# A change to a kernel

A Trainium2 kernel in raw Bass. Each change is traced through the code before it is run; then its result is given, and at the end why.

## The inputs

From the reference program:

~~~python
D_MODEL = 1024
BATCH = 1
SEQ = 256
DEPTH = 2
DEC_BATCH = 8
DEC_SEQ = 1
PAST_LEN = 2048
PAGE_SIZE = 128
N_MIXERS = 2
N_A_LAYERS = (DEPTH + 1) // 2
N_B_LAYERS = DEPTH // 2
CHUNK = 128
GMLP_WIDTH = D_MODEL
GMLP_GROUPS = 8
GMLP_GROUP_DIM = GMLP_WIDTH // GMLP_GROUPS
CONV_WIDTH = 31
CONV_STATE = CONV_WIDTH - 1
N_MEM = 256
XATTN_HEADS = 4
XATTN_HEAD_DIM = D_MODEL // XATTN_HEADS
FFN_DIM = 2816
N_EXPERTS = 8
TOP_K = 2
EXPERT_DIM = 3584
RMS_EPS = 1e-6
LN_EPS = 1e-5
kernel_name = "hybrid_gmlp_conformer_xattn_moe_step"
_drawn_inputs = setup_inputs
def setup_inputs(seed: int = 0) -> dict:
    key = jax.random.key(seed)
    ks = iter(jax.random.split(key, 40))
    def nrm(shape, scale):
        return jax.random.normal(next(ks), shape, jnp.float32) * scale
    def gain(shape):
        return 1.0 + nrm(shape, 0.05)
    d = D_MODEL
    return {
        "x_prompt": nrm((BATCH, SEQ, d), 1.0),
        "x_sample": nrm((DEC_BATCH, DEC_SEQ, d), 1.0),
        "mem_prompt": nrm((BATCH, N_MEM, d), 1.0),
        "cache_mem_k": nrm((DEPTH, DEC_BATCH, N_MEM, XATTN_HEADS, XATTN_HEAD_DIM), 1.0),
        "cache_mem_v": nrm((DEPTH, DEC_BATCH, N_MEM, XATTN_HEADS, XATTN_HEAD_DIM), 1.0),
        "state_conv": nrm((N_B_LAYERS, DEC_BATCH, CONV_STATE, d), 0.5),
        "norm_mix": gain((DEPTH, d)),
        "norm_xattn": gain((DEPTH, d)),
        "norm_ffn": gain((DEPTH, d)),
        "norm_mem": gain((DEPTH, d)),
        "norm_final": gain((d,)),
        "w_xq": nrm((DEPTH, d, d), d ** -0.5),
        "w_xk": nrm((DEPTH, d, d), d ** -0.5),
        "w_xv": nrm((DEPTH, d, d), d ** -0.5),
        "w_xo": nrm((DEPTH, d, d), d ** -0.5),
        "a_w_in": nrm((N_A_LAYERS, d, 2 * GMLP_WIDTH), d ** -0.5),
        "a_ln_g": gain((N_A_LAYERS, GMLP_WIDTH)),
        "a_ln_b": nrm((N_A_LAYERS, GMLP_WIDTH), 0.02),
        "a_w_s": nrm((N_A_LAYERS, GMLP_GROUPS, CHUNK, CHUNK), CHUNK ** -0.5),
        "a_b_s": 1.0 + nrm((N_A_LAYERS, GMLP_GROUPS, CHUNK), 0.1),
        "a_w_out": nrm((N_A_LAYERS, GMLP_WIDTH, d), GMLP_WIDTH ** -0.5),
        "b_w_pw1": nrm((N_B_LAYERS, d, 2 * d), d ** -0.5),
        "b_w_dw": nrm((N_B_LAYERS, CONV_WIDTH, d), CONV_WIDTH ** -0.5),
        "b_b_dw": nrm((N_B_LAYERS, d), 0.02),
        "b_ln_g": gain((N_B_LAYERS, d)),
        "b_ln_b": nrm((N_B_LAYERS, d), 0.02),
        "b_w_pw2": nrm((N_B_LAYERS, d, d), d ** -0.5),
        "ffn_w_gate": nrm((N_A_LAYERS, d, FFN_DIM), d ** -0.5),
        "ffn_w_up": nrm((N_A_LAYERS, d, FFN_DIM), d ** -0.5),
        "ffn_w_down": nrm((N_A_LAYERS, FFN_DIM, d), FFN_DIM ** -0.5),
        "moe_w_router": nrm((N_B_LAYERS, d, N_EXPERTS), d ** -0.5),
        "moe_w_gate": nrm((N_B_LAYERS, N_EXPERTS, d, EXPERT_DIM), d ** -0.5),
        "moe_w_up": nrm((N_B_LAYERS, N_EXPERTS, d, EXPERT_DIM), d ** -0.5),
        "moe_w_down": nrm((N_B_LAYERS, N_EXPERTS, EXPERT_DIM, d), EXPERT_DIM ** -0.5),
    }
def setup_inputs(seed=0):
    import zlib
    import numpy as np
    out = dict(_drawn_inputs(seed))
    spreads = {}
    factors = {'norm_xattn': 2.901, 'a_ln_b': 2.883}
    for name, (base, spread) in spreads.items():
        noise = np.random.default_rng([zlib.crc32(name.encode()), seed]).standard_normal(out[name].shape)
        drawn = base * np.exp(spread * noise) if base else spread * noise
        out[name] = __import__('jax').numpy.asarray(drawn.astype(out[name].dtype))
    for name, factor in factors.items():
        out[name] = (out[name] * factor).astype(out[name].dtype)
    return out
~~~

## The kernel

This version passes the check below. Parts that the changes do not touch are left out, as marked.

~~~python
from contextlib import ExitStack
import concourse.bass as bass
from concourse import mybir
F32 = mybir.dt.float32
F32R = mybir.dt.float32r
I32 = mybir.dt.int32
ALU = mybir.AluOpType
ACT = mybir.ActivationFunctionType
AX = mybir.AxisListType
P = 128
D = 1024
KT = D // P
TP = 256
TS = 8
T = TP + TS
MEM = 256
HEADS = 4
HD = D // HEADS
# ... lines 19 to 27 left out
SCALE = float(HD) ** -0.5
RAW = 6
SPLIT = 3
PIECE = 2048
PC = 256
(V_MIX, V_XATT, V_FFN, V_MEM, V_ALNG, V_ALNB, V_BDW, V_BLNG, V_BLNB, V_DW) = (0, 2, 4, 6, 8, 9, 10, 11, 12, 13)
NV = V_DW + TAPS
# ... lines 35 to 57 left out
EC = 512
CH = EDIM // EC
CAP = 128
def dense_pieces():
    out, first = [], {}
    def add(stage, weight, col, k0=0, nk=KT, opens=True, closes=True):
        first.setdefault(stage, len(out))
        out.append((weight, k0, nk, col, opens, closes))
    def whole(stage, weight, cols, base=0):
# ... lines 67 to 94 left out
PIECES, GROUP, FIRST = dense_pieces()
ND = len(PIECES)
assert ND % RAW == 0 and ND % SPLIT == 0
EP = []
# ... lines 99 to 104 left out
assert NE % RAW == 0 and NE % SPLIT == 0
OPEN = 4
TURN = [(0, p) for p in range(OPEN, NE - 2)] + [(1, p) for p in range(OPEN)] + [(0, NE - 2), (0, NE - 1)]
# ... lines 108 to 113 stand in the diff
        ("o_t", 4), ("s_o", 2), ("os_t", 1)]
for _name, _count in (
# ... lines 116 to 122 stand in the diff
def job_no(name, j=0):
    kind = name[:-1]
    if kind == "q_bc" and j >= 12:
        return AUX["q_bd" + name[-1]] + j - 12
    if kind == "scores":
        return AUX[("scores_l", "scores_r")[j // 2] + name[-1]] + j % 2
    return AUX[name] + j
# ... lines 130 to 136 stand in the diff
    def __call__(self, ins):
        self.count += 1
        return ins.then_inc(self.chain, 1)
    def settle(self, lag=0):
        self.until(self.count - lag)
# ... lines 142 to 145 left out
def build_step(nc, ctx, a, out):
    place = [-(-nc.sbuf_base // 32) * 32]
    def at(name, shape, dt, off=None):
        size = 4
        for n in shape[1:]:
            size *= n
        if off is None:
            off = place[0]
            place[0] += -(-size // 32) * 32
        assert off % 32 == 0 and off + size <= nc.sbuf_usable_end, (name, off + size, nc.sbuf_usable_end)
        return nc.alloc_sbuf_tensor_at(name, shape, dt, offset=off)
    def sem(name):
        return ctx.enter_context(nc.semaphore(name))
# ... lines 159 to 161 left out
    vecs = at("vecs", [P, KT, NV], F32)
    ident = at("ident", [P, P], F32)
    ones = at("ones", [P, P], F32)
# ... lines 165 to 169 left out
    small = at("small", [P, 48], F32)
# ... lines 171 to 177 left out
    sq = at("sq", [P, KT, T], F32)
    c_off = place[0]
# ... lines 180 to 221 left out
    junk = at("junk", [P, 3, D], F32, e_off)
    yl = at("yl", [P, 3, 2, D], F32, e_off)
    frow = at("frow", [P, D], F32, b_off + 12288)
    ytok = at("ytok", [P, 3, D], F32, e_off + 24576)
# ... lines 226 to 229 left out
    iota = at("iota", [P, CAP], F32, e_off + 45120)
    tri = at("tri", [P, P], F32, e_off + 45632)
    xeh = at("xeh", [P, KT, 2 * CAP], F32R, b_off + 16896)
    xel = at("xel", [P, KT, 2 * CAP], F32R, b_off + 25344)
    xg = at("xg", [CAP, D], F32, c_off)
    hTh = at("hTh", [P, 2, EC], F32R, c_off + 4096)
    hTl = at("hTl", [P, 2, EC], F32R, c_off + 8192)
    oeh = at("oeh", [CAP, D], F32R, c_off + 12288)
# ... lines 238 to 243 stand in the diff
    tok = at("tok", [P, 8], F32, stat_off + 2048)
    slots = at("slots", [CAP, 2, 4], I32, stat_off + 2080)
    xinv = at("xinv", [CAP, 2], F32, stat_off + 2112)
# ... lines 247 to 249 left out
    bank = [nc.alloc_psum_tensor(f"bank{i}", [P, 512], F32) for i in range(8)]
    eps_r, eps_l = small[:, 0:1], small[:, 1:2]
    ws0, bs0 = small[:, 8:16], bsb[:, :, 0]
    order8 = small[:, 24:32]
    landed = [sem(f"raw{i}_landed") for i in range(RAW)]
    hi_done, lo_done, piece_done, tile0_done = sem("hi_done"), sem("lo_done"), sem("piece_done"), sem("tile0_done")
    evac = [sem(f"bank{i}_evac") for i in range(4)]
    aux_ready = sem("aux_ready")
    aux_free = [sem(f"aux{i}_free") for i in range(4)]
    act_own, dve_own, pool_own = sem("act_own"), sem("dve_own"), sem("pool_own")
    x_done, xn_done, xh_done, xoh_done, osh_done, mh_done, m_done, sq_done = (
        sem(n) for n in ("x_done", "xn_done", "xh_done", "xoh_done", "osh_done", "mh_done", "m_done", "sq_done"))
    consts, ld_x, ld_rows, ld_ws, ld_misc, ld_state, ld_wr, ld_grow = (
        sem(n) for n in ("consts", "ld_x", "ld_rows", "ld_ws", "ld_misc", "ld_state", "ld_wr", "ld_grow"))
    ld_mem = [sem(f"ld_mem{m}") for m in range(2)]
    kv_in = [sem(f"kv{i}_in") for i in range(3)]
    mem_sum, mem_root, mem_n, ws_masked, kst_out, vm_out, stored, eps_set = (
        sem(n) for n in ("mem_sum", "mem_root", "mem_n", "ws_masked", "kst_out", "vm_out", "stored", "eps_set"))
    ah_done, a_done, lnsq_done, lnv_done, conv_done, nmax_done, p_done, snmax_done, sp_done, vused, pad_done = (
        sem(n) for n in ("ah_done", "a_done", "lnsq_done", "lnv_done", "conv_done", "nmax_done", "p_done", "snmax_done",
                         "sp_done", "vused", "pad_done"))
    gate_gap, gate_exp, mask_done, flag_ready, moe_const = (
        sem(n) for n in ("gate_gap", "gate_exp", "mask_done", "flag_ready", "moe_const"))
    t_ready, xt_ready, idx_ready, sca_ready, prep_ready = (
        sem(n) for n in ("t_ready", "xt_ready", "idx_ready", "sca_ready", "prep_ready"))
    tok_stored, xn_ready, xg_in, idx_done, ot_done, scattered, ot_free, zeroed, yl_in, part_added = (
        sem(n) for n in ("tok_stored", "xn_ready", "xg_in", "idx_done", "ot_done", "scattered", "ot_free", "zeroed", "yl_in",
                         "part_added"))
# ... lines 278 to 284 stand in the diff
    gate_done, af_done, glu_done, diag_done, diag_used = (
        sem(n) for n in ("gate_done", "af_done", "glu_done", "diag_done", "diag_used"))
    y_stored, taps_done = sem("y_stored"), sem("taps_done")
    fin_start, fin_sum, fin_root, fin_done = (sem(n) for n in ("fin_start", "fin_sum", "fin_root", "fin_done"))
# ... lines 289 to 297 left out
    moe = {"g": a["moe_w_gate"].rearrange("o e (t p) n -> p (o e t) n", p=P),
           "u": a["moe_w_up"].rearrange("o e (t p) n -> p (o e t) n", p=P),
           "d": a["moe_w_down"].rearrange("o e (t p) n -> p (o e t) n", p=P)}
    def moe_source(e, p):
        kind, c, half = EP[p]
# ... lines 303 to 330 left out
    def job_out(name, j=0):
        n = job_no(name, j)
        return aux_free[n % 4], n // 4 + 1
    def job_bank(name, j=0):
        return bank[4 + job_no(name, j) % 4]
# ... lines 336 to 389 left out
    def _(pool):
        own = Own(pool, pool_own)
# ... lines 392 to 448 left out
        for half in range(2):
            src = a["state_conv"][0, 4 * half:4 * half + 4].rearrange("s j d -> (s j) d")
# ... lines 451 to 468 left out
        pool.dma_start(grow[:, :], a["norm_final"].rearrange("(o d) -> o d", o=1).to_broadcast([P, D])).then_inc(ld_grow, 16)
# ... lines 470 to 476 left out
        own.settle()
        pool.affine_select(out=tri[:, :], in_=tri[:, :], compare_op=ALU.is_gt, fill=0.0, base=0,
# ... lines 479 to 486 stand in the diff
            pool.wait_ge(ot_done, 2 + 2 * (7 * ps + e + 1))
            pool.indirect_dma_start(parts_dram, bass.IndirectOffsetOnAxis(slots[:, e % 2, 1:2], 0), ot[:, :],
# ... lines 489 to 495 left out
        def run_pass(ps):
            if ps > 0:
# ... lines 498 to 500 left out
                for t in range(2):
                    pool.dma_start(parts_rows(parts_dram)[:, t, :, :], yl[:, t, :, :]).then_inc(zeroed, 16)
# ... lines 503 to 524 stand in the diff
        most = pool.value_load(flag[0:1, 0:1])
        with pool.If(most > CAP):
            for ps in range(1, 3):
                run_pass(ps)
    @block.tensor
    def _(pe):
        def aux(name, j=0):
            n = job_no(name, j)
            if n >= 4:
                pe.wait_ge(aux_free[n % 4], n // 4)
            return bank[4 + n % 4]
        def product(stage, count, hi, lo, ready=None, tokens_stationary=False, start=0, post=None):
            for n in range(FIRST[stage] + start, FIRST[stage] + start + count):
                _, k0, nk, _, opens, closes = PIECES[n]
                g = GROUP[n]
                pe.wait_ge(lo_done, n + 1)
                for o in range(2):
# ... lines 542 to 544 left out
                    for k in range(nk):
# ... lines 546 to 549 left out
                        first, last = opens and k == 0, closes and k == nk - 1
# ... lines 551 to 556 left out
                        else:
                            x_hi, x_lo = hi[:, k0 + k, :], lo[:, k0 + k, :]
                            y = bank[b][:, 0:hi.shape[2]]
                            cols = slice(o * P, (o + 1) * P)
# ... lines 561 to 568 left out
        def channel_sum(job, src, waits, order=range(KT)):
# ... lines 570 to 760 left out
        for j in range(4):
            y = aux("c_tok", j)
            for kk in range(4):
# ... lines 764 to 766 left out
                else:
                    mm = turn(y[0:TS, kk * P:(kk + 1) * P], se[:, k, :, STATE], P)
            mm.then_inc(aux_ready, 1)
# ... lines 770 to 778 stand in the diff
                    mm = turn(y[0:n_rows, kk * P:(kk + 1) * P], hT[:, k, tt * P:tt * P + n_rows], P)
                mm.then_inc(aux_ready, 1)
        E1 = EXPERTS + 1
        def logits(y, first, last):
            for k in range(first, last):
                pe.wait_ge(*residual_out("o1", 4, k))
                for tt, n_rows in TT:
                    mm = pe.matmul(y[0:n_rows, tt * 16:tt * 16 + EXPERTS], hT[:, k, tt * P:tt * P + n_rows], wr[:, k, :],
# ... lines 787 to 799 stand in the diff
        y = aux("pos", 0)
        for tt, n_rows in TT:
# ... lines 802 to 808 left out
        for tt, n_rows in TT:
            mm = pe.matmul(y[:, 0:E1], ones[0:n_rows, :], chosen[0:n_rows, tt, :], start=(tt == 0), stop=(tt == 2))
        mm.then_inc(aux_ready, 1)
        G, U, ACC, TB, XB = (bank[0], bank[2]), (bank[1], bank[3]), (bank[4], bank[5]), bank[6], bank[7]
        def indices(ps, e, first=False):
            pe.wait_ge(sf_built, 8 * ps + e + 1)
            if not first:
                pe.wait_ge(xel_done, 2 * (8 * ps + e))
            for tt, n_rows in TT:
                mm = pe.matmul(XB[:, 0:3], sf[0:n_rows, tt, :],
                               val[0:n_rows, tt, :, :].rearrange("p e v -> p (e v)")[:, bass.ds(3 * e, 3)],
# ... lines 820 to 831 stand in the diff
            pe.wait_ge(xel_done, 2 * (8 * ps + 8))
            for tt, n_rows in TT:
                pe.matmul(XB[:, tt * P:tt * P + n_rows], sf[0:n_rows, tt, :], ident[0:n_rows, 0:n_rows], is_transpose=True,
# ... lines 835 to 845 left out
        def piece(ps, e, i, de, p, slot, last=False):
            kind, c, half = EP[p]
# ... lines 848 to 853 stand in the diff
                transposes(ps, x, CH - 1, (7 * xs + CH - 1) % 2)
            if kind == "u" and half == 1 and de == 0 and not opens:
                if last and c == 1:
                    prepare(ps)
                if not last and c == 2:
                    indices(ps, e + 1)
                if not last and c in (4, 5):
                    tokens_turned(ps, e + 1, c - 4)
# ... lines 862 to 868 stand in the diff
                    pe.wait_ge(h_done, chunk(ps, x, c) - 1)
                else:
# ... lines 871 to 881 stand in the diff
                    starts, stops = c == 0 and k == 0, c == CH - 1 and k == 3
                else:
                    rows_of = slice(xs * CAP, (xs + 1) * CAP)
                    x_hi, x_lo = xeh[:, 4 * half + k, rows_of], xel[:, 4 * half + k, rows_of]
                    starts, stops = half == 0 and k == 0, half == 1 and k == 3
                pe.matmul(y[:, :], x_hi, w_hi, start=starts, stop=False)
                pe.matmul(y[:, :], x_hi, w_lo, start=False, stop=False)
                mm = pe.matmul(y[:, :], x_lo, w_hi, start=False, stop=stops)
            mm.then_inc(piece_done, 1)
# ... lines 891 to 893 left out
        def last_expert(ps):
# ... lines 895 to 897 left out
            for j, dst in enumerate((XB, TB, ACC[0], ACC[1], G[1], U[1])):
# ... lines 899 to 902 left out
                cols = slice(half * 512, (half + 1) * 512)
                pe.matmul(dst[0:n_rows, :], st[:, tt * P:tt * P + n_rows], oeh[:, cols], start=True, stop=False)
                pe.matmul(dst[0:n_rows, :], st[:, tt * P:tt * P + n_rows], oel[:, cols], start=False,
                          stop=True).then_inc(sca_ready, 1)
        def run_pass(ps):
# ... lines 908 to 918 stand in the diff
            else:
                with pe.Fori(0, EXPERTS // 2 - 1) as q:
# ... lines 921 to 928 stand in the diff
        most = pe.value_load(flag[0:1, 0:1])
        with pe.If(most > CAP):
# ... lines 931 to 934 left out
    def _(act):
        own = Own(act, act_own)
        def width(n):
            return PIECES[n][2] * PC if n < ND else PIECE
        def split(n):
            act.wait_ge(landed[n % RAW], 16 * (n // RAW + 1))
            if n >= SPLIT:
                act.wait_ge(piece_done, n - SPLIT + 1)
            w = width(n)
            act.activation(whi[:, n % SPLIT, 0:w], raw[:, n % RAW, 0:w], ACT.Copy).then_inc(hi_done, 1)
# ... lines 945 to 951 left out
        def job_copy(name, j, dst, rows_=P, cols=512):
            act.wait_ge(aux_ready, job_no(name, j) + 1)
            act.activation(dst, job_bank(name, j)[0:rows_, 0:cols], ACT.Copy).then_inc(job_out(name, j)[0], 1)
# ... lines 955 to 957 left out
        def feed(tag, row=None):
            for k in range(KT):
                act.wait_ge(xn_done, XN[tag] + k + 1)
                scale = 1.0 if row is None else vecs[:, k, row:row + 1]
# ... lines 962 to 1155 left out
        for k in range(KT + 1):
            if k < KT:
                act.wait_ge(lnx_done, k + 1)
                act.activation(sq[:, k, :], cv[:, k, :], ACT.Silu, bias=vecs[:, k, V_BLNB:V_BLNB + 1],
                               scale=vecs[:, k, V_BLNG:V_BLNG + 1]).then_inc(xn_done, 1)
            if k > 0:
                act.wait_ge(xn_done, XN["conv"] + k)
                act.activation(xh[:, k - 1, :], sq[:, k - 1, :], ACT.Copy).then_inc(xh_done, 1)
        for j in range(4):
            if j < 2:
                job_copy("c_tok", j, c_out[:, j * 512:(j + 1) * 512], STATE)
            else:
                job_copy("c_tok", j, cs_out[:, (j - 2) * 512:(j - 1) * 512], TS)
# ... lines 1169 to 1186 stand in the diff
        def split_moe(ps, e, i):
            n = OPEN + i
            act.wait_ge(landed[n % RAW], 16 * (ND // RAW + ps * (EXPERTS * NE // RAW) + e * (NE // RAW) + n // RAW + 1))
            act.wait_ge(piece_done, place_no(ps, e, i) - SPLIT + 1)
            act.activation(whi[:, n % SPLIT, :], raw[:, n % RAW, :], ACT.Copy).then_inc(hi_done, 1)
        def tokens_hi(ps, e, half, slot, src=XB):
# ... lines 1193 to 1198 stand in the diff
        def piece(ps, e, i, de, p, slot, last=False):
            kind, c, half = EP[p]
            x, xs = e + de, (slot + de) % 2
            side = (7 * xs + c) % 2
            opens = i < 0 and c == 0
            if kind == "g" and half == 1:
                act.wait_ge(piece_done, place_no(ps, e, i) + 1)
                act.activation(hb[:, side, :], G[side][:, :], ACT.Silu).then_inc(silu_done, 1)
            if kind == "u" and half == 0 and not opens:
                h_hi(ps, x, c - 1, 1 - side)
            if last and kind == "d" and c == CH - 2 and half == 0:
                h_hi(ps, x, CH - 1, (7 * xs + CH - 1) % 2)
            if kind == "g" and half == 0 and de == 0 and not opens and not last and c in (5, 6):
                tokens_hi(ps, e + 1, c - 5, 1 - slot)
            if not last or i + SPLIT < len(LAST_TURN):
                split_moe(ps, e, i + SPLIT)
        def expert(ps, e, slot):
# ... lines 1216 to 1219 left out
            for half in range(2):
                act.activation(ot[:, half * 512:(half + 1) * 512], ACC[half][:, :], ACT.Copy).then_inc(ot_done, 1)
        def last_expert(ps):
            e = EXPERTS - 1
            for i, (de, p) in enumerate(LAST_TURN):
                piece(ps, e, i, de, p, e % 2, last=True)
            act.activation(small[:, 46:47], small[:, 45:46], ACT.Sqrt)
            act.wait_ge(prep_done, ps + 1)
            act.wait_ge(ot_free, 7 * ps + e + 1)
            for half in range(2):
                act.wait_ge(piece_done, place_no(ps, e, len(LAST_TURN)) - 1 + half)
                act.activation(oeh[:, half * 512:(half + 1) * 512], ACC[half][:, :], ACT.Copy, scale=gr[:, 0:1])\
                    .then_inc(oeh_done, 1)
        def run_pass(ps):
# ... lines 1234 to 1241 stand in the diff
                for e in range(EXPERTS - 1):
                    expert(ps, e, e % 2)
# ... lines 1244 to 1248 left out
        def finish(added):
            for tt, n_rows in enumerate(ROWS):
                act.wait_ge(y_added, added + 4 + tt)
                act.activation(junk[0:n_rows, tt, :], ytok[0:n_rows, tt, :], ACT.Square,
                               accum_out=small[0:n_rows, 32 + tt:33 + tt]).then_inc(fin_sum, 1)
                act.wait_ge(fin_sum, tt + 1)
                act.activation(small[0:n_rows, 36 + tt:37 + tt], small[0:n_rows, 32 + tt:33 + tt], ACT.Sqrt,
                               bias=eps_r[0:n_rows, :], scale=1.0 / D).then_inc(fin_root, 1)
# ... lines 1257 to 1270 left out
    def _(dve):
        own = Own(dve, dve_own)
        def width(n):
            return PIECES[n][2] * PC if n < ND else PIECE
        def split(n):
            dve.wait_ge(hi_done, n + 1)
            w = width(n)
            dve.tensor_tensor(wlo[:, n % SPLIT, 0:w], raw[:, n % RAW, 0:w], whi[:, n % SPLIT, 0:w].bitcast(F32),
                              ALU.subtract).then_inc(lo_done, 1)
# ... lines 1280 to 1286 left out
        def job_copy(name, j, dst, rows_=P, cols=512):
            dve.wait_ge(aux_ready, job_no(name, j) + 1)
            dve.tensor_copy(dst, job_bank(name, j)[0:rows_, 0:cols]).then_inc(job_out(name, j)[0], 1)
        def to_sbuf(dst, base):
            def post(n):
                for o in range(2):
                    dve.wait_ge(*tile_ready(n, o))
                    f = (PIECES[n][3] - base) // P + o
                    dve.tensor_copy(dst[:, f, :], piece_bank(n, o)[:, 0:dst.shape[2]]).then_inc(tile_out(n, o)[0], 1)
            return post
        def add_residual(n):
# ... lines 1298 to 1302 left out
            for o in range(2):
                dve.wait_ge(*tile_ready(n, o))
# ... lines 1305 to 1311 stand in the diff
                    own(dve.tensor_tensor(sq[:, 0:2, :], sq[:, 0:2, :], sq[:, 2:4, :], ALU.add))
        def last_square():
            own(dve.tensor_tensor(sq[:, 6:8, :], hT[:, 6:8, :], hT[:, 6:8, :], ALU.mult))
            own.settle(1)
            own(dve.tensor_tensor(sq[:, 0:2, :], sq[:, 0:2, :], sq[:, 4:6, :], ALU.add))
            own.settle()
            own(dve.tensor_tensor(sq[:, 0:2, :], sq[:, 0:2, :], sq[:, 6:8, :], ALU.add))
            fold()
        def fold():
            own.settle()
            dve.tensor_tensor(sq[:, 0, :], sq[:, 0, :], sq[:, 1, :], ALU.add).then_inc(sq_done, 1)
        def residual_lo(row, tag):
            for k in range(KT):
                dve.wait_ge(xh_done, FEED[tag] + k + 1)
                dve.scalar_tensor_tensor(out=xl[:, k, :], in0=hT[:, k, :], scalar=vecs[:, k, row:row + 1],
                                         in1=xh[:, k, :].bitcast(F32), op0=ALU.mult, op1=ALU.subtract).then_inc(x_done, 1)
# ... lines 1328 to 1344 left out
        def feed_lo(tag, row=None):
            for k in range(KT):
                dve.wait_ge(xh_done, FEED[tag] + k + 1)
                hi = xh[:, k, :].bitcast(F32)
                if row is None:
                    ins = dve.tensor_tensor(xl[:, k, :], sq[:, k, :], hi, ALU.subtract)
# ... lines 1351 to 1641 left out
        for k in range(KT):
            dve.tensor_tensor(cv[:, k, :], cv[:, k, :], stat[:, 2, :], ALU.mult).then_inc(lnx_done, 1)
        feed_lo("conv")
# ... lines 1645 to 1654 stand in the diff
        dve.tensor_copy(rt[0:TS, 3, 2, 0:E], y[0:TS, 32:32 + E]).then_inc(job_out("route")[0], 1)
        dve.wait_ge(*job_out("route"))
        own.settle()
# ... lines 1658 to 1672 left out
        top1, top2, best = rt[:, 10, :, 0:1], rt[:, 11, :, 0:1], rt[:, 9, :, 0:1]
        sel1, sel2, L2 = rt[:, 5, :, 0:E], rt[:, 8, :, 0:E], rt[:, 6, :, 0:E]
        first_of_largest(L, top1, rt[:, 4, :, 0:E], best, sel1)
        own(dve.scalar_tensor_tensor(out=L2, in0=sel1, scalar=-3.0e38, in1=L, op0=ALU.mult, op1=ALU.add))
        own.settle()
        first_of_largest(L2, top2, rt[:, 4, :, 0:E], best, sel2)
# ... lines 1679 to 1703 stand in the diff
            dve.wait_ge(hi_done, place_no(ps, e, i) + 1)
            dve.tensor_tensor(wlo[:, n % SPLIT, :], raw[:, n % RAW, :], whi[:, n % SPLIT, :].bitcast(F32),
                              ALU.subtract).then_inc(lo_done, 1)
        def build_sf(column):
            for tt, n_rows in enumerate(ROWS):
                ins = dve.tensor_scalar(sf[0:n_rows, tt, :], iota[0:n_rows, :], rt[0:n_rows, 2, tt, bass.ds(column, 1)],
                                        rt[0:n_rows, 0, tt, bass.ds(column, 1)], ALU.is_equal, ALU.mult)
            ins.then_inc(sf_built, 1)
        def slots_out(ps, e, slot, first=False):
            dve.wait_ge(idx_ready, 8 * ps + e + 1)
            if not first:
                dve.wait_ge(ot_free, 7 * ps + e)
            dve.tensor_copy(slots[:, slot, 0:1], XB[:, 0:1])
# ... lines 1717 to 1723 stand in the diff
                dve.scalar_tensor_tensor(out=xg[:, cols], in0=xg[:, cols], scalar=xinv[:, slot:slot + 1], in1=frow[:, cols],
                                         op0=ALU.mult, op1=ALU.mult).then_inc(xn_ready, 1)
        def tokens_lo(ps, e, half, slot, src=XB):
            dve.wait_ge(xeh_done, 2 * (8 * ps + e) + half + 1)
# ... lines 1728 to 1733 stand in the diff
            dve.tensor_copy(gr[:, 0:1], XB[:, 272:273]).then_inc(prep_done, 1)
        def h_lo(ps, e, c, side):
# ... lines 1736 to 1743 stand in the diff
            gexp, den, w1, w2 = rt[:, 13, :, 0:1], rt[:, 14, :, 0:1], rt[:, 15, :, 0:1], rt[:, 15, :, 1:2]
            own(dve.tensor_scalar(den, gexp, 1.0, None, ALU.add))
            own.settle()
            own(dve.reciprocal(w1, den))
            own.settle()
            own(dve.tensor_tensor(w2, gexp, w1, ALU.mult))
            own(dve.tensor_tensor(sel1, sel1, wide(w1), ALU.mult))
            own.settle()
            own(dve.tensor_tensor(sel2, sel2, wide(w2), ALU.mult))
            own.settle()
            own(dve.tensor_tensor(rt[:, 1, :, 0:E], sel1, sel2, ALU.add))
            own.settle()
# ... lines 1756 to 1763 left out
        def piece(ps, e, i, de, p, slot, last=False):
            kind, c, half = EP[p]
            x, xs = e + de, (slot + de) % 2
            side = (7 * xs + c) % 2
            opens = i < 0 and c == 0
            if kind == "u" and half == 0 and not opens:
                h_lo(ps, x, c - 1, 1 - side)
            if kind == "u" and half == 1:
                dve.wait_ge(silu_done, chunk(ps, x, c) + 1)
                dve.wait_ge(piece_done, place_no(ps, e, i) + 1)
                dve.tensor_tensor(hb[:, side, :], hb[:, side, :], U[side][:, :], ALU.mult).then_inc(h_done, 1)
            if last and kind == "d" and c == CH - 2 and half == 0:
                h_lo(ps, x, CH - 1, (7 * xs + CH - 1) % 2)
            if kind == "g" and half == 0 and de == 0 and not opens:
                if last:
                    if c == 2:
                        take_prepared(ps)
                    if c in (3, 4, 5):
                        parts_added(ps, c - 3)
                elif c == 1:
                    build_sf(e + 1)
                elif c == 3:
                    slots_out(ps, e + 1, 1 - slot)
                elif c == 4:
                    tokens_normed(ps, e + 1, 1 - slot)
                elif c in (5, 6):
                    tokens_lo(ps, e + 1, c - 5, 1 - slot)
            if not last or i + SPLIT < len(LAST_TURN):
                split_moe(ps, e, i + SPLIT)
# ... lines 1793 to 1795 left out
        def last_expert(ps):
# ... lines 1797 to 1805 left out
            for j, src in enumerate((XB, TB, ACC[0], ACC[1], G[1], U[1])):
# ... lines 1807 to 1809 left out
                dve.tensor_tensor(y, y, src[0:ROWS[tt], :], ALU.add).then_inc(y_added, 1)
        def run_pass(ps):
            if not (isinstance(ps, int) and ps == 0):
                dve.wait_ge(y_added, 6 * ps)
                dve.tensor_scalar(rt[:, 2, :, :], rt[:, 2, :, :], float(-CAP), None, ALU.add).then_inc(pos_moved, 1)
                dve.tensor_scalar(val[:, :, :, 1], val[:, :, :, 1], float(CAP), None, ALU.add).then_inc(pos_moved, 1)
                dve.wait_ge(pos_moved, 2 * ps)
                for n in range(SPLIT):
                    split_moe(ps, 0, n - OPEN)
            else:
# ... lines 1820 to 1835 stand in the diff
            else:
                with dve.Fori(0, EXPERTS // 2 - 1) as q:
                    expert(ps, 2 * q, 0)
# ... lines 1839 to 1857 left out
        own.count, own.waited = chain
# ... lines 1859 to 1884 left out
~~~

## The check

Each version is built for the chip and then run in the instruction-level simulator with its race detector on. The run must end, and the outputs must be finite and agree with the reference within bounds. A version can fail by a data race, a semaphore race, a deadlock, NaN or inf, wrong values, a read of memory that it has not written, or a refusal by the build. The simulator fills memory that was never written with NaN and refuses most reads of bytes that still belong to an earlier tile. The race detector takes semaphore waits and drains, with what follows from them, as order. Queue order serves between TensorE's matmuls and transposes, except in the row-tile case below; on another engine it does not order a compute instruction's write after an earlier compute instruction's read, whatever the distance. It also counts as data races, when nothing orders them, two engines on one PSUM bank and 32-partition quadrant, reads included; two matmuls from different row tiles of one tiling mode into one bank and quadrant; and two Pool instructions in which different Q7 cores both read or both write the same 16 partitions, the cores being counted from each operand's start partition. A wait on an engine's compute instruction covers its earlier compute instructions. Most reads of SBUF or PSUM bytes last written under another tensor's name are refused, padding included.

## Change 1, to the kernel above

~~~diff
--- before.py
+++ after.py
@@ -108,6 +108,7 @@
 LAST_TURN = [(0, p) for p in range(OPEN, NE)]
 PAIRS = 2 * T
 ROWS = (P, P, TS)
+TURNED = ((("ya", 0), ("ya", 1), ("ya", 2)), (("yb", 0), ("yb", 1), ("yc", 0)))
 SCATTER = ((0, 0), (1, 0), (2, 0), (0, 1), (1, 1), (2, 1))
 AUX, _n = {}, 0
 _ATT = [("rms_xatt", 1), ("q_bc", 12), ("scores_l", 2), ("q_bd", 4), ("scores_r", 2), ("s_t", 1), ("p_t", 4), ("ps_t", 1),
@@ -116,7 +117,7 @@
     [("vec", 1), ("mem_t", 4), ("x_t", 8), ("ws_t", 2), ("ws_0", 1), ("rms_mix0", 1), ("k_tok0", 4), ("ln_a0", 1), ("ln_b0", 1),
      ("v_smp", 2), ("v_tok", 4), ("mixed", 4)] + [(n + "0", c) for n, c in _ATT]
     + [("rms_ffn0", 1), ("rms_mix1", 1), ("state_t", 4), ("pconv", len(PE_CONV)), ("ln_a1", 1), ("k_tok1", 4), ("ln_b1", 1), ("c_tok", 4)]
-    + [(n + "1", c) for n, c in _ATT] + [("ya", 3), ("route", 1), ("yb", 3), ("pos", 2)]
+    + [(n + "1", c) for n, c in _ATT] + [("ya", 3), ("route", 1), ("yb", 2), ("tsum", 1), ("yc", 1), ("pos", 2)]
 ):
     AUX[_name] = _n
     _n += _count
@@ -130,7 +131,7 @@
 XW = {n: 8 * i for i, n in enumerate(["mix0", "mixed", "xatt0", "att0", "ffn0", "mix1", "mem1", "conv", "xatt1", "att1"])}
 FEED = {n: 8 * i for i, n in enumerate(["mix0", "mixed", "xatt0", "ffn0", "mix1", "conv", "xatt1"])}
 XN = {n: 8 * i for i, n in enumerate(["mix0", "mixed", "conv"])}
-SQ = {n: i + 1 for i, n in enumerate(["mix0", "in_v", "xatt0", "ffn0", "mix1", "xatt1"])}
+SQ = {n: i + 1 for i, n in enumerate(["mix0", "in_v", "xatt0", "ffn0", "mix1", "xatt1", "moe"])}
 class Own:
     def __init__(self, eng, chain):
         self.eng, self.chain, self.count, self.waited = eng, chain, 0, 0
@@ -238,6 +239,7 @@
     oel = at("oel", [CAP, D], F32R, c_off + 16384)
     ot = at("ot", [CAP, D], F32, c_off + 12288)
     zeros = at("zeros", [P, 2, D], F32, c_off + 8192)
+    sfn = at("sfn", [P, 3, CAP], F32, c_off + 4096)
     grow = at("grow", [P, D], F32, c_off + 20480)
     rt = at("rt", [P, 16, 3, EXPERTS + 1], F32, stat_off)
     val = at("val", [P, 3, EXPERTS, 3], F32, stat_off + 1760)
@@ -278,7 +280,8 @@
     silu_done, hTh_done, xeh_done, oeh_done = (sem(n) for n in ("silu_done", "hTh_done", "xeh_done", "oeh_done"))
     h_done, hTl_done, xel_done, oel_done, y_added, sf_built, prep_done, pos_moved = (
         sem(n) for n in ("h_done", "hTl_done", "xel_done", "oel_done", "y_added", "sf_built", "prep_done", "pos_moved"))
-    ld_frow, wr_scaled, tok_sum, tok_root = (sem(n) for n in ("ld_frow", "wr_scaled", "tok_sum", "tok_root"))
+    ld_frow, wr_scaled, sfn_built, xt0_ready, xe0h_done, xe0_done = (
+        sem(n) for n in ("ld_frow", "wr_scaled", "sfn_built", "xt0_ready", "xe0h_done", "xe0_done"))
     v_scaled, v_summed, va_in, vb_in, vc_in, vd_in, dq_done = (
         sem(n) for n in ("v_scaled", "v_summed", "va_in", "vb_in", "vc_in", "vd_in", "dq_done"))
     samples_done, lnx_done, rsum_done = sem("samples_done"), sem("lnx_done"), sem("rsum_done")
@@ -479,8 +482,7 @@
                            pattern=[[1, P]], channel_multiplier=-1).then_inc(moe_const, 1)
         def gather(ps, e):
             pool.wait_ge(idx_done, 8 * ps + e + 1)
-            if 8 * ps + e > 0:
-                pool.wait_ge(xt_ready, 2 * (8 * ps + e))
+            pool.wait_ge(xt_ready, 2 * (8 * ps + e))
             pool.indirect_dma_start(xg[:, :], None, tokens_dram,
                                     bass.IndirectOffsetOnAxis(slots[:, e % 2, 0:1], 0)).then_inc(xg_in, 16)
         def scatter(ps, e):
@@ -503,22 +505,23 @@
                 pool.dma_start(parts_dram[2 * TP:PAIRS, :].rearrange("(p k) d -> p k d", k=2),
                                yl[0:TS, 2, :, :]).then_inc(zeroed, 16)
                 pool.wait_ge(zeroed, 48 * (ps + 1))
-            gather(ps, 0)
+            if ps > 0:
+                gather(ps, 0)
             for e in range(EXPERTS - 1):
                 gather(ps, e + 1)
                 scatter(ps, e)
             parts(ps)
-        def store_tokens(name, half):
+        def store_tokens(half):
             cols = slice(half * 512, (half + 1) * 512)
-            for tt in range(3):
-                pool.wait_ge(*job_out(name, tt))
+            for job in TURNED[half]:
+                pool.wait_ge(*job_out(*job))
             pool.dma_start(tokens_dram[0:TP, cols].rearrange("(t p) d -> p t d", p=P), ytok[:, 0:2, cols]).then_inc(tok_stored, 16)
             pool.dma_start(tokens_dram[TP:T, cols], ytok[0:TS, 2, cols]).then_inc(tok_stored, 16)
         pool.sem_inc(ot_free, 1)
-        store_tokens("ya", 0)
+        store_tokens(0)
         pool.wait_ge(piece_done, ND)
         pool.dma_start(frow[:, :], a["norm_ffn"][1:2, :].to_broadcast([P, D])).then_inc(ld_frow, 16)
-        store_tokens("yb", 1)
+        store_tokens(1)
         pool.wait_ge(tok_stored, 64)
         run_pass(0)
         pool.wait_ge(flag_ready, 1)
@@ -770,9 +773,9 @@
         product("pw2", 4, x_hi, x_lo, (x_done, XW["conv"]))
         attention(1)
         TT = ((0, P), (1, P), (2, TS))
-        def residual_turned(name, half):
-            for tt, n_rows in TT:
-                y = aux(name, tt)
+        def residual_turned(half, first, last):
+            for tt, n_rows in TT[first:last]:
+                y = aux(*TURNED[half][tt])
                 for kk in range(4):
                     k = 4 * half + kk
                     pe.wait_ge(*residual_out("o1", 4, k))
@@ -787,13 +790,20 @@
                                    start=(tt == 0 and k == 0), stop=(k == KT - 1), skip_group_check=True)
             return mm
         product("o1", 3, x_hi, x_lo, (x_done, XW["att1"]))
-        residual_turned("ya", 0)
+        residual_turned(0, 0, 3)
         pe.wait_ge(wr_scaled, 1)
         route = aux("route")
         logits(route, 0, 4)
         product("o1", 1, x_hi, x_lo, start=3)
         logits(route, 4, KT).then_inc(aux_ready, 1)
-        residual_turned("yb", 1)
+        residual_turned(1, 0, 2)
+        y = aux("tsum")
+        pe.wait_ge(sq_done, SQ["moe"])
+        for tt, n_rows in TT:
+            mm = pe.matmul(y[0:n_rows, tt:tt + 1], sq[:, 0, tt * P:tt * P + n_rows], ones[:, 0:1], start=(tt == 0), stop=True,
+                           skip_group_check=True)
+        mm.then_inc(aux_ready, 1)
+        residual_turned(1, 2, 3)
         pe.wait_ge(mask_done, 1)
         pe.wait_ge(moe_const, 4)
         chosen = rt[:, 0, :, :]
@@ -820,12 +830,21 @@
                                start=(tt == 0), stop=(tt == 2), skip_group_check=True)
             mm.then_inc(idx_ready, 1)
         def tokens_turned(ps, e, half, dst=XB):
-            pe.wait_ge(xn_ready, 2 * (8 * ps + e) + half + 1)
+            pe.wait_ge(xn_ready, 2 * (8 * ps + e) + half - 1)
             if half == 1 and dst is XB:
                 pe.wait_ge(xel_done, 2 * (8 * ps + e) + 1)
             for k in range(4):
                 mm = turn(dst[:, k * P:(k + 1) * P], xg[:, (4 * half + k) * P:(4 * half + k + 1) * P], P)
             mm.then_inc(xt_ready, 1)
+        def tokens_picked(pair, dst):
+            for job in TURNED[pair // 2]:
+                pe.wait_ge(*job_out(*job))
+            for k in range(2):
+                d = (2 * pair + k) * P
+                for tt, n_rows in TT:
+                    mm = pe.matmul(dst[:, k * P:(k + 1) * P], ytok[0:n_rows, tt, d:d + P], sfn[0:n_rows, tt, :],
+                                   start=(k == 0 and tt == 0), stop=(tt == 2), skip_group_check=True)
+            mm.then_inc(xt_ready if pair % 2 else xt0_ready, 1)
         def prepare(ps):
             e = EXPERTS - 1
             pe.wait_ge(sf_built, 8 * ps + 8)
@@ -848,6 +867,7 @@
             x, xs = e + de, (slot + de) % 2
             side = (7 * xs + c) % 2
             opens = i < 0 and c == 0
+            picked = opens and kind == "g" and isinstance(ps, int) and ps == 0
             if kind == "u" and half == 0 and not opens:
                 transposes(ps, x, c - 1, 1 - side)
             if last and kind == "d" and c == CH - 2 and half == 1:
@@ -862,7 +882,7 @@
             pe.wait_ge(lo_done, place_no(ps, e, i) + 1)
             if half == 0:
                 if kind == "g":
-                    if c == 0:
+                    if c == 0 and not picked:
                         pe.wait_ge(xel_done, 2 * (8 * ps + x) + (1 if opens else 2))
                     pe.wait_ge(silu_done, chunk(ps, x, c) - 1)
                 elif kind == "u":
@@ -871,11 +891,15 @@
                     pe.wait_ge(hTl_done, chunk(ps, x, c) + 1)
                     if c == 0:
                         pe.wait_ge(ot_done, 2 * (7 * ps + x + 1))
-            elif opens and kind == "g":
+            elif opens and kind == "g" and not picked:
                 pe.wait_ge(xel_done, 2 * (8 * ps + x) + 2)
             y = {"g": G[side], "u": U[side], "d": ACC[half]}[kind]
             n = (OPEN + i) % SPLIT
             for k in range(4):
+                if picked and k < 3:
+                    pe.wait_ge(xe0_done, 3 * half + k + 1)
+                elif picked:
+                    pe.wait_ge(xel_done, half + 1)
                 w_hi, w_lo = whi[:, n, k * EC:(k + 1) * EC], wlo[:, n, k * EC:(k + 1) * EC]
                 if kind == "d":
                     x_hi, x_lo = hTh[:, side, k * P:(k + 1) * P], hTl[:, side, k * P:(k + 1) * P]
@@ -908,11 +932,21 @@
             opens = isinstance(ps, int) and ps == 0
             if not opens:
                 pe.wait_ge(y_added, 6 * ps)
-            indices(ps, 0, first=opens)
-            tokens_turned(ps, 0, 0)
-            tokens_turned(ps, 0, 1, TB)
+            if opens:
+                pe.wait_ge(sfn_built, 1)
+                for j in range(2):
+                    pe.wait_ge(*job_out("pos", j))
+                for pair, dst in enumerate((XB, TB, ACC[0], ACC[1])):
+                    tokens_picked(pair, dst)
+            else:
+                indices(ps, 0)
+                tokens_turned(ps, 0, 0)
+                tokens_turned(ps, 0, 1, TB)
             for p in range(OPEN):
                 piece(ps, 0, p - OPEN, 0, p, 0)
+            if opens:
+                pe.wait_ge(xel_done, 2)
+                indices(ps, 0, first=True)
             if isinstance(ps, int) and ps == 0:
                 for e in range(EXPERTS - 1):
                     expert(ps, e, e % 2)
@@ -921,8 +955,8 @@
                     expert(ps, 2 * q, 0)
                     expert(ps, 2 * q + 1, 1)
                 expert(ps, EXPERTS - 2, 0)
-        for name, j in (("yb", 1), ("yb", 2), ("pos", 0)):
-            pe.wait_ge(*job_out(name, j))
+        for name in ("tsum", "yc"):
+            pe.wait_ge(*job_out(name))
         run_pass(0)
         last_expert(0)
         pe.wait_ge(flag_ready, 1)
@@ -1169,18 +1203,14 @@
         pieces("pw2", 4, tail=lambda: residual_hi(V_XATT + 1, "pw2", 4, "q1"))
         attention(1)
         pieces("o1", 4)
-        def squares(name, half):
-            for tt, n_rows in enumerate(ROWS):
-                cols = slice(half * 512, (half + 1) * 512)
-                act.wait_ge(*job_out(name, tt))
-                act.activation(junk[0:n_rows, tt, cols], ytok[0:n_rows, tt, cols], ACT.Square,
-                               accum_out=small[0:n_rows, 16 + 3 * half + tt:17 + 3 * half + tt]).then_inc(tok_sum, 1)
-        squares("ya", 0)
-        for tt, n_rows in enumerate(ROWS):
-            job_copy("yb", tt, ytok[0:n_rows, tt, 512:D], n_rows)
-        squares("yb", 1)
-        act.wait_ge(tok_sum, 7)
-        act.activation(small[:, 2:5], small[:, 45:48], ACT.Sqrt, bias=eps_r, scale=1.0 / D).then_inc(tok_root, 1)
+        act.activation(small[:, 46:47], eps_r, ACT.Sqrt)
+        job_copy("yb", 0, ytok[:, 0, 512:D])
+        act.wait_ge(aux_ready, AUX["tsum"] + 1)
+        act.activation(small[:, 2:4], job_bank("tsum")[:, 0:2], ACT.Sqrt, bias=eps_r, scale=1.0 / D)
+        act.activation(small[0:TS, 4:5], job_bank("tsum")[0:TS, 2:3], ACT.Sqrt, bias=eps_r[0:TS, :], scale=1.0 / D)\
+            .then_inc(job_out("tsum")[0], 1)
+        job_copy("yb", 1, ytok[:, 1, 512:D])
+        job_copy("yc", 0, ytok[0:TS, 2, 512:D], TS)
         act.wait_ge(gate_gap, 1)
         act.activation(rt[:, 13, :, 0:1], rt[:, 12, :, 0:1], ACT.Exp).then_inc(gate_exp, 1)
         G, XB, TB, ACC = (bank[0], bank[2]), bank[7], bank[6], (bank[4], bank[5])
@@ -1193,6 +1223,12 @@
             act.wait_ge(xt_ready, 2 * (8 * ps + e) + half + 1)
             act.activation(xeh[:, 4 * half:4 * half + 4, slot * CAP:(slot + 1) * CAP],
                            src[:, :].rearrange("p (k r) -> p k r", k=4), ACT.Copy).then_inc(xeh_done, 1)
+        def tokens_picked_hi(pair, src):
+            act.wait_ge(xt_ready if pair % 2 else xt0_ready, pair // 2 + 1)
+            for k in range(2):
+                ins = act.activation(xeh[:, 2 * pair + k, 0:CAP], src[:, k * P:(k + 1) * P], ACT.Copy,
+                                     scale=vecs[:, 2 * pair + k, V_FFN + 1:V_FFN + 2])
+            ins.then_inc(xeh_done if pair % 2 else xe0h_done, 1)
         def h_hi(ps, e, c, side):
             act.wait_ge(t_ready, chunk(ps, e, c) - 1)
             act.activation(hTh[:, side, :], TB[:, :], ACT.Copy).then_inc(hTh_done, 1)
@@ -1234,8 +1270,11 @@
             if not (isinstance(ps, int) and ps == 0):
                 for n in range(SPLIT):
                     split_moe(ps, 0, n - OPEN)
-            for half in range(2):
-                tokens_hi(ps, 0, half, 0, (XB, TB)[half])
+                for half in range(2):
+                    tokens_hi(ps, 0, half, 0, (XB, TB)[half])
+            else:
+                for pair, src in enumerate((XB, TB, ACC[0], ACC[1])):
+                    tokens_picked_hi(pair, src)
             for p in range(OPEN):
                 piece(ps, 0, p - OPEN, 0, p, 0)
             if isinstance(ps, int) and ps == 0:
@@ -1305,7 +1344,7 @@
                 f = PIECES[n][3] // P + o
                 dve.tensor_tensor(hT[:, f, :], hT[:, f, :], piece_bank(n, o)[:, 0:T], ALU.add).then_inc(tile_out(n, o)[0], 1)
             dve.wait_ge(*tile_out(n, 1))
-            if f < KT - 1 and n < FIRST["o1"]:
+            if f < KT - 1:
                 own(dve.tensor_tensor(sq[:, f - 1:f + 1, :], hT[:, f - 1:f + 1, :], hT[:, f - 1:f + 1, :], ALU.mult))
                 if f == 5:
                     own.settle(1)
@@ -1645,10 +1684,12 @@
         pieces("pw2", 4, add_residual, tail=lambda: residual_lo(V_XATT + 1, "xatt1"))
         attention(1)
         E = EXPERTS
+        inv_tok = small[:, 5:8]
         own(dve.memset(rt[:, :, :, :], 0.0))
+        own(dve.memset(inv_tok, 1.0))
         pieces("o1", 3, add_residual)
         add_residual(ND - 1)
-        own.settle()
+        last_square()
         dve.wait_ge(aux_ready, AUX["route"] + 1)
         y = job_bank("route")
         own(dve.tensor_copy(rt[:, 3, 0:2, 0:E], y[:, 0:32].rearrange("p (t e) -> p t e", e=16)[:, :, 0:E]))
@@ -1679,25 +1720,32 @@
         own(dve.tensor_tensor(rt[:, 0, :, 0:E], sel1, sel2, ALU.add))
         own.settle()
         dve.sem_inc(mask_done, 1)
-        split(ND - 1 + SPLIT)
+        own(dve.tensor_tensor(rt[:, 12, :, 0:1], top2, top1, ALU.subtract))
+        dve.wait_ge(*job_out("tsum"))
+        own(dve.reciprocal(inv_tok[:, 0:2], small[:, 2:4]))
+        own(dve.reciprocal(inv_tok[0:TS, 2:3], small[0:TS, 4:5]))
+        own.settle()
+        own(dve.tensor_tensor(rt[:, 12, :, 1:2], rt[:, 0, :, 0:1], inv_tok.unsqueeze(2), ALU.mult))
+        dve.tensor_tensor(rt[:, 12, :, 0:1], rt[:, 12, :, 0:1], inv_tok.unsqueeze(2), ALU.mult).then_inc(gate_gap, 1)
         dve.wait_ge(moe_const, 4)
-        token = tok[:, 0:3].unsqueeze(2).to_broadcast([P, 3, E])
-        own(dve.tensor_copy(val[:, :, :, 0], token))
-        own(dve.scalar_tensor_tensor(out=val[:, :, :, 1], in0=token, scalar=2.0, in1=sel2, op0=ALU.mult, op1=ALU.add))
-        own(dve.tensor_tensor(rt[:, 12, :, 0:1], top2, top1, ALU.subtract))
-        inv_tok = small[:, 5:8]
-        dve.wait_ge(tok_sum, 6)
-        dve.tensor_tensor(small[:, 45:48], small[:, 16:19], small[:, 19:22], ALU.add).then_inc(tok_sum, 1)
         dve.wait_ge(aux_ready, AUX["pos"] + 1)
         y = job_bank("pos", 0)
         own(dve.tensor_copy(rt[:, 2, 0:2, :], y[:, 0:32].rearrange("p (t e) -> p t e", e=16)[:, :, 0:E + 1]))
         dve.tensor_copy(rt[0:TS, 2, 2, :], y[0:TS, 32:33 + E]).then_inc(job_out("pos", 0)[0], 1)
         dve.wait_ge(*job_out("pos", 0))
-        dve.wait_ge(tok_root, 1)
-        own(dve.reciprocal(inv_tok, small[:, 2:5]))
         own.settle()
+        for tt, n_rows in enumerate(ROWS):
+            ins = dve.tensor_scalar(sfn[0:n_rows, tt, :], iota[0:n_rows, :], rt[0:n_rows, 2, tt, 0:1], rt[0:n_rows, 12, tt, 1:2],
+                                    ALU.is_equal, ALU.mult)
+        ins.then_inc(sfn_built, 1)
+        dve.wait_ge(aux_ready, AUX["pos"] + 2)
+        dve.tensor_reduce(small[:, 40:41], job_bank("pos", 1)[:, 0:E], AX.X, ALU.max).then_inc(job_out("pos", 1)[0], 1)
+        split(ND - 1 + SPLIT)
+        token = tok[:, 0:3].unsqueeze(2).to_broadcast([P, 3, E])
+        own(dve.tensor_copy(val[:, :, :, 0], token))
+        own(dve.scalar_tensor_tensor(out=val[:, :, :, 1], in0=token, scalar=2.0, in1=sel2, op0=ALU.mult, op1=ALU.add))
         own(dve.tensor_copy(val[:, :, :, 2], inv_tok.unsqueeze(2).to_broadcast([P, 3, E])))
-        dve.tensor_tensor(rt[:, 12, :, 0:1], rt[:, 12, :, 0:1], inv_tok.unsqueeze(2), ALU.mult).then_inc(gate_gap, 1)
+        own.settle()
         G, U, ACC, TB, XB = (bank[0], bank[2]), (bank[1], bank[3]), (bank[4], bank[5]), bank[6], bank[7]
         def split_moe(ps, e, i):
             n = OPEN + i
@@ -1717,7 +1765,7 @@
             dve.tensor_copy(xinv[:, slot:slot + 1], XB[:, 2:3])
             dve.tensor_scalar(slots[:, slot, 1:2], XB[:, 1:2], tok[:, 3:4], None, ALU.add).then_inc(idx_done, 1)
         def tokens_normed(ps, e, slot):
-            dve.wait_ge(xg_in, 16 * (8 * ps + e + 1))
+            dve.wait_ge(xg_in, 16 * (8 * ps + e))
             dve.wait_ge(idx_done, 8 * ps + e + 1)
             for half in range(2):
                 cols = slice(half * 512, (half + 1) * 512)
@@ -1728,6 +1776,13 @@
             rows_of = slice(slot * CAP, (slot + 1) * CAP)
             dve.tensor_tensor(xel[:, 4 * half:4 * half + 4, rows_of], src[:, :].rearrange("p (k r) -> p k r", k=4),
                               xeh[:, 4 * half:4 * half + 4, rows_of].bitcast(F32), ALU.subtract).then_inc(xel_done, 1)
+        def tokens_picked_lo(pair, src):
+            dve.wait_ge(xeh_done if pair % 2 else xe0h_done, pair // 2 + 1)
+            for k in range(2):
+                kk = 2 * pair + k
+                dve.scalar_tensor_tensor(out=xel[:, kk, 0:CAP], in0=src[:, k * P:(k + 1) * P],
+                                         scalar=vecs[:, kk, V_FFN + 1:V_FFN + 2], in1=xeh[:, kk, 0:CAP].bitcast(F32),
+                                         op0=ALU.mult, op1=ALU.subtract).then_inc(xel_done if kk % 4 == 3 else xe0_done, 1)
         def take_prepared(ps):
             dve.wait_ge(prep_ready, ps + 1)
             dve.tensor_copy(st[:, :], XB[:, 0:T])
@@ -1736,8 +1791,6 @@
             dve.wait_ge(hTh_done, chunk(ps, e, c) - 1)
             dve.tensor_tensor(hTl[:, side, :], TB[:, :], hTh[:, side, :].bitcast(F32), ALU.subtract).then_inc(hTl_done, 1)
         def gates():
-            dve.wait_ge(aux_ready, AUX["pos"] + 2)
-            dve.tensor_reduce(small[:, 40:41], job_bank("pos", 1)[:, 0:E], AX.X, ALU.max).then_inc(job_out("pos", 1)[0], 1)
             dve.wait_ge(*job_out("pos", 1))
             dve.tensor_copy(flag[:, 0:1], small[:, 40:41]).then_inc(flag_ready, 1)
             dve.wait_ge(gate_exp, 1)
@@ -1820,16 +1873,23 @@
                 own(dve.scalar_tensor_tensor(out=val[:, :, :, 1], in0=val[:, :, :, 1], scalar=float(-PAIRS), in1=rt[:, 2, :, 0:E],
                                              op0=ALU.add, op1=ALU.subtract))
                 own.settle()
-            build_sf(0)
-            slots_out(ps, 0, 0, first=True)
             if isinstance(ps, int) and ps == 0:
+                for pair, src in enumerate((XB, TB, ACC[0], ACC[1])):
+                    tokens_picked_lo(pair, src)
+                for p in range(OPEN):
+                    piece(ps, 0, p - OPEN, 0, p, 0)
+                build_sf(0)
+                slots_out(ps, 0, 0, first=True)
+                gates()
                 dve.wait_ge(ld_frow, 16)
-                gates()
-            tokens_normed(ps, 0, 0)
-            for half in range(2):
-                tokens_lo(ps, 0, half, 0, (XB, TB)[half])
-            for p in range(OPEN):
-                piece(ps, 0, p - OPEN, 0, p, 0)
+            else:
+                build_sf(0)
+                slots_out(ps, 0, 0, first=True)
+                tokens_normed(ps, 0, 0)
+                for half in range(2):
+                    tokens_lo(ps, 0, half, 0, (XB, TB)[half])
+                for p in range(OPEN):
+                    piece(ps, 0, p - OPEN, 0, p, 0)
             if isinstance(ps, int) and ps == 0:
                 for e in range(EXPERTS - 1):
                     expert(ps, e, e % 2)
~~~

### Trace

**Step 1. The hunks.**
- Tables: `TURNED` is added. The tail of `AUX` becomes ya 3, route 1, yb 2, tsum 1, yc 1, pos 2. `SQ["moe"]` = 7.
- `sfn` [P,3,128] F32 at c_off+4096, over the start of `hTh`. Semaphores `sfn_built`, `xt0_ready`, `xe0h_done`, `xe0_done` are added; `tok_sum` and `tok_root` go.
- Pool: no gather for expert 0 in pass 0; `gather` always waits on `xt_ready`; `store_tokens` uses `TURNED`.
- TensorE: `tsum` matmuls, `tokens_picked` into banks 7, 6, 4, 5, per-k waits in `picked` pieces, and `indices(0)` after the four opening pieces.
- ScalarE: token squares removed, roots taken from the `tsum` bank, `tokens_picked_hi`.
- VectorE: squares during the last o1, `inv_tok` earlier, `sfn`, `split(ND-1+SPLIT)` later, the flag reduce moved, `tokens_picked_lo`, slots and gates after the opening pieces.

**Step 2. Aux jobs.** Let ya0 = n. Then route = n+3, yb0 = n+4, yb1 = n+5, tsum = n+6, yc = n+7, pos = n+8 and n+9. Each takes a bank after job-4: tsum after ya2, yc after route, pos0 after yb0, pos1 after yb1. TensorE issues in exactly this order, with one `aux_ready` each. Could the fixed banks 4 to 7 still be in use? The last four jobs are tsum, yc, pos0, pos1; TensorE waits on `("tsum", "yc")` and on both pos jobs before `tokens_picked`. Closed for any residue of n.

**Step 3. Squares.** The test is now `f < KT - 1`. f=1 writes sq 0:2 and f=3 writes 2:4. f=5 writes 4:6, settles all but itself, then adds 2:4 into 0:2. `last_square` issues 6:8, and `settle(1)` covers 4:6 and the add; the next two adds are each settled before the following one, and `fold` raises `sq_done` to 7. TensorE waits on `SQ["moe"]` = 7. The six earlier names give 6, so the count agrees. `sq` is placed without an explicit offset, though other tensors share its bytes. Readers of it inside attention(1) are left out; the same squares already ran during layer 0's output projection.

**Step 4. tsum.** tt=0 writes column 0 with start, clearing the bits of all four quadrants. tt=1 column 1 and tt=2 column 2 (rows 0:8) find clear bits and overwrite, as the Trainium skill's PSUM page states for a matmul without first_mm. ScalarE reads `[:, 0:2]` on all rows and column 2 on 0:8, so nothing unwritten is read. VectorE waits on tsum's release, which covers both roots. `inv_tok` rows 8 and up of column 2 hold the memset 1.0, settled inside `last_square`.

**Step 5. A removed writer.** `last_expert` on ScalarE still runs `activation(small[:, 46:47], small[:, 45:46], ACT.Sqrt)`. Column 45 was written by the removed `small[:, 45:48]` sum. Is it now unwritten? The initialising lines of `small` are left out. The passing code read `small[:, 16:19]` and `small[:, 19:22]` on all 128 partitions, though `squares` wrote columns 18 and 21 only on rows 0:8. Those rows therefore had an earlier writer, which points to a whole-tensor memset but does not prove column 45. This remains a possible fault.

**Step 6. Around sfn.** Column 1 of `rt[:,12]` is mask × inv. It and the positions are settled before `sfn`, and the third position tile is covered by `job_out("pos", 0)`. `moe_const` 4 covers `iota`. `sfn` takes 3·128·4 = 1536 bytes, c_off+4096 to 5632; `xg` ends at 4096 and `zeros` begins at 8192. ScalarE writes `hTh` there only after `t_ready`, which TensorE raises after all picks; closed. Former users on TensorE and ScalarE are covered by the pos and tsum waits; any DMA on those bytes is in omitted lines.

**Step 7. Deadlock walk.** VectorE raises `mask_done`, then waits for tsum. TensorE issued tsum before waiting on `mask_done`, and ScalarE needs only yb0 and tsum. It then copies yb1 and yc, which frees yb1's bank for pos1. `gate_gap` follows tsum, so ScalarE reaches Exp and then the picks. `split(ND+2)` precedes VectorE's run, so opening piece 2 gets its `lo_done`. No cycle.

**Step 8. Picks.** Pair 0 goes to bank 7, pair 1 to bank 6, pairs 2 and 3 to banks 4 and 5. In each, k=0,tt=0 opens, and k=1,tt=0 overwrites clear bits. The shapes are lhsT [n,128], rhs [n,128], output [128,128]. K=8 starts at row 0, as in `indices`. `ytok` is read only on the rows its copies write, after `TURNED[pair // 2]`. The result is token × inv; ScalarE and VectorE scale by `vecs[..., V_FFN + 1]`, layer 1's norm_ffn. Empty slots are zero, as with the old `xinv`. Each bank is read by VectorE only after ScalarE has finished that pair, so no bank collision.

**Step 9. Counts.** `xt0_ready` and `xe0h_done` reach 2, `xt_ready` and `xeh_done` reach 2. `xe0_done` takes kk 0,1,2,4,5,6 = 6; `xel_done` takes kk 3,7 = 2. TensorE waits 1,2,3 and xel 1, then 4,5,6 and xel 2. Gathers: pass 0 makes 7, so expert 1 waits 16 and pass 1 expert 0 waits 128 = 16·(7+1). `xn_ready`: expert 1 half 0 waits 1; expert 7 half 1 waits 14; pass 1 expert 0 half 0 waits 15 = 14+1. All agree. Gather 1 waits `xt_ready` 2, which the picks supply.

**Step 10. Late indices and slots.** VectorE builds sf(0) after its four pieces, then TensorE does `indices(0)`. That write to bank 7 follows `xel_done` 2. Does `indices(1)` overwrite bank 7 before `slots_out(0)` has read it? Its `xel_done` wait of 2 no longer covers that read, but `sf_built` 2 comes from `build_sf(1)`, behind `slots_out(0)` on VectorE; that wait closes it. `build_sf(1)` overwrites `sf` after `idx_ready` 1. Banks 4 and 5 are written by "d" pieces after `xel_done` 2.

**Step 11. Lost order through the gather.** `hTl` lies on `zeros`. Its first write used to follow `xg_in`. Now it follows `ld_frow` 16, waited on before expert 0's loop. Pass 0's `zeroed` wait is left out; if it stands among the omitted lines before `store_tokens`, `ld_frow` carries it. `frow` is read first for expert 1, after the same wait. `val` and `sel2` are settled before `gates` changes `sel2`.

**Step 12. Weighing.** Counts, banks and values agree. The riskiest printed new access is `indices(1)` over the late `slots_out(0)` read, closed by `pe.wait_ge(sf_built, 8 * ps + e + 1)`. What remains rests on omitted lines: column 45 of `small` first, then DMA users of reused bytes. The forecast is a pass.

Verdict before the run: it passes the check (chance of passing: 77 in 100).

### Result

The version read memory that it had not written, or went out of bounds.

~~~text
RuntimeError: Attempt to read data for sbuf tensor small_59 (id: 16) accessed memory that's uninitialized
~~~

## Trying a fix

Step 5 names this fault: the message's uninitialized read of `small` fits `small[:, 45:46]`, read in ScalarE's `last_expert` after the change removed the `small[:, 45:48]` sum. The repair can supply an initialised source; `eps_r` already feeds the change's own earlier Sqrt.

~~~diff
--- before.py
+++ after.py
@@ -1260,5 +1260,5 @@
             for i, (de, p) in enumerate(LAST_TURN):
                 piece(ps, e, i, de, p, e % 2, last=True)
-            act.activation(small[:, 46:47], small[:, 45:46], ACT.Sqrt)
+            act.activation(small[:, 46:47], eps_r, ACT.Sqrt)
             act.wait_ge(prep_done, ps + 1)
             act.wait_ge(ot_free, 7 * ps + e + 1)
~~~

The input becomes column 0, which the same engine already reads over all partitions as the source of the new Sqrt before `tsum`. No printed instruction reads column 46, so its value does not matter, and no count or space changes. The stop may have hidden a later fault: the DMA users of the bytes under `hTl` stand in left-out lines, and the late `indices(0)` was not exercised to the end. A pass is likelier. Chance of passing: 82 in 100.

The patched version passed the check.

The run confirms the cause and the cure on the check; the patched version was not run on a chip. The read now has a written source, and nothing is given up. Writing column 45 beforehand would also serve. The forecast's "the late `indices(0)` was not exercised to the end" is false: ScalarE reaches `last_expert` only after waits on later experts' pieces, which TensorE issues after `indices(0)`.

## Why change 1 failed

The rule is the check's own: most reads of memory that the version has not written are refused, this activation's included, even where nothing uses the result. Before the change the sum wrote columns 45 to 47 and raised `tok_sum` to 7, and ScalarE waited for 7, so the later read was initialised and ordered. On a chip the stale bytes would yield an unused number, so by the printed code only the checker objects (not run).

The trace in hindsight. The forecast of the trace was wrong. Step 5 reached the exact place and then argued it down. It reasoned that columns 18 and 21, beyond rows 0:8, must have had an earlier writer, and took this to point to a memset of the whole tensor. That evidence says nothing of column 45.

The printed code leaned the other way. Column 45 had one printed writer, and the diff deletes it. The change also adds `act.activation(small[:, 46:47], eps_r, ACT.Sqrt)`, while the twin in `last_expert` kept the old source. That contrast suggests a missed edit.

Step 12 then listed column 45 as something that "rests on omitted lines" and forecast a pass, although the printed lines showed a reader without a writer. The counts in steps 2, 3 and 9 hold on a recount. The patched version passed with that one source changed, so the check met no second fault.

To carry over. When a change removes a computation, search for every remaining read of the columns it wrote, activations whose result nothing uses included. Evidence that other columns of the same tensor were initialised does not supply a writer for this one.
